# A change to a kernel

A Trainium2 kernel in raw Bass. Each change is traced through the code before it is run; then its result is given, and at the end why.

## The inputs

From the reference program:

~~~python
D_MODEL = 1024
BATCH = 1
SEQ = 128
DEPTH = 1
DEC_BATCH = 1
DEC_SEQ = 128
PAST_LEN = 128
GRID_W = 64
POOL_WIDTH = 512
POOL_GROUPS = 4
POOL_GROUP_DIM = POOL_WIDTH // POOL_GROUPS
POOL_WINDOWS = (2, 4, 8, 16)
RWKV_WIDTH = 512
RWKV_HEAD_SIZE = 64
RWKV_HEADS = RWKV_WIDTH // RWKV_HEAD_SIZE
DECAY_LORA = 64
AAA_LORA = 64
GATE_LORA = 128
N_EXPERTS = 32
TOP_K = 4
D_FF = 1024
SWIGLU_ALPHA = 1.702
SWIGLU_LIMIT = 7.0
RMS_EPS = 1e-6
GN_EPS = 1e-5 * RWKV_HEAD_SIZE
N_MOD = 6
OFF_R = POOL_WIDTH
OFF_MERGE = OFF_R + 3 * RWKV_WIDTH + 2 * DECAY_LORA + 2 * AAA_LORA + GATE_LORA
IN_COLS = OFF_MERGE + 2 * D_MODEL
SHIFT_COLS = OFF_MERGE - OFF_R
kernel_name = "pool_birwkv7_moe_prefix_dit"
~~~

The reference program's inputs, by name, type and shape:

~~~text
x_prompt: float32 [1, 128, 1024]
x_sample: float32 [1, 128, 1024]
state_fwd: float32 [1, 1, 8, 64, 64]
state_bwd: float32 [1, 1, 8, 64, 64]
c: float32 [1, 1024]
c_ctx: float32 [1024]
w_mod: float32 [1, 1024, 6144]
b_mod: float32 [1, 6144]
norm_mix_w: float32 [1, 1024]
w_in: float32 [1, 1024, 4480]
b_merge: float32 [1, 2048]
pool_w: float32 [1, 4, 128, 128]
pool_scale: float32 [1, 512]
w_pool_out: float32 [1, 512, 1024]
shift_mu: float32 [1, 1920]
decay_w0: float32 [1, 2, 512]
decay_w2: float32 [1, 2, 64, 512]
iclr_a0: float32 [1, 2, 512]
iclr_a2: float32 [1, 2, 64, 512]
gate_w2: float32 [1, 128, 512]
k_k: float32 [1, 512]
k_a: float32 [1, 512]
r_k: float32 [1, 8, 64]
ln_x_w: float32 [1, 512]
ln_x_b: float32 [1, 512]
w_rwkv_out: float32 [1, 512, 1024]
w_o: float32 [1, 1024, 1024]
norm_ffn_w: float32 [1, 1024]
router_w: float32 [1, 1024, 32]
router_b: float32 [1, 32]
expert_w_gu: float32 [1, 32, 1024, 2048]
expert_b_gu: float32 [1, 32, 2048]
expert_w_down: float32 [1, 32, 1024, 1024]
expert_b_down: float32 [1, 32, 1024]
norm_final_w: float32 [1024]
~~~

## The kernel

This version passes the check below. Parts that the changes do not touch are left out, as marked.

~~~python
import concourse.bass as bass
from concourse import mybir
from contextlib import ExitStack
F32 = mybir.dt.float32
I32 = mybir.dt.int32
U32 = mybir.dt.uint32
ALU = mybir.AluOpType
ACT = mybir.ActivationFunctionType
AX = mybir.AxisListType
P = 128
D = 1024
T = 128
NS = 2
TT = NS * T
KT = D // P
POOLW = 512
RW = 512
NT = RW // P
HS = 64
GRID_W = 64
RCOLS = 3 * RW + 3 * P
RTILES = RCOLS // P
OFF_M = POOLW + RCOLS
WINDOWS = (2, 4, 8, 16)
NE = 32
FF = 1024
SLOTS = 64
EXTRA = 16
ITEMS = NE + EXTRA + 1
DECAY = 0.6065306597126334
LIMIT = 7.0
ALPHA = 1.702
RMS_EPS = 1e-6
GN_EPS = 1e-5 * HS
RING = 12
FRING = 8
CW = 2048
GU_CHUNKS = KT
DN_CHUNKS = 4
def front_chunks():
    out = [("w_mod", 256 * i, 256) for i in range(8)]
    out += [("w_in", POOLW + 256 * i, 256) for i in range(RTILES // 2)] + [("w_in", OFF_M - P, P)]
    out += [("w_in", 0, 256), ("w_in", 256, 256)]
    out += [("w_mod", 2048 + 256 * i, 256) for i in range(16)]
    out += [("w_in", OFF_M + 256 * i, 256) for i in range(8)]
    out += [("w_pool_out", 512 * i, 512) for i in range(2)]
    out += [("w_rwkv_out", 512 * i, 512) for i in range(2)]
    out += [("w_o", 256 * i, 256) for i in range(4)]
    return out
MG = 4
MW = 256
CHUNKS = front_chunks()
NF = len(CHUNKS)
C_MODA, C_RWKV, C_POOL, C_MODB, C_MERGE, C_POUT, C_ROUT, C_WO = 0, 8, 16, 18, 34, 42, 44, 46
# ... lines 55 to 70 left out
def slot_of(c):
    return c % FRING if c < C_POUT else (6, 7, 0, 1, 4, 5, 2, 3)[c - C_POUT]
def freed(c):
    if c < C_POUT:
        return released(c - FRING)
    if c < C_WO:
        return released(C_MERGE + (c - C_POUT) + 4)
    return (("kq_mm", 4), ("kq_mm", 8), ("rout_used", KT), ("rout_used", KT))[c - C_WO]
USE = [sum(slot_of(b) == slot_of(c) for b in range(c + 1)) for c in range(NF)]
FRONT_USES = [sum(slot_of(c) == s for c in range(NF)) for s in range(RING)]
def trunk_kernel(nc, A, O, scratch):
    ctx = ExitStack()
    sems = {}
    def S(name):
        if name not in sems:
            sems[name] = ctx.enter_context(nc.semaphore(name))
        return sems[name]
    def sb(name, shape, dt=F32):
        return ctx.enter_context(nc.sbuf_tensor(name, shape, dt))
    ring = sb("ring", [P, RING, CW])
    ident = sb("ident", [P, P])
    ones = sb("ones", [P, P])
    upp = sb("upp", [P, P])
# ... lines 94 to 98 left out
    iota2 = sb("iota2", [P, P])
    eidx = sb("eidx", [P, P])
# ... lines 101 to 113 left out
    epsr = sb("epsr", [P, 1])
# ... lines 115 to 120 left out
    grow = rows_a[0:2 * NS * KT, :]
    x = sb("x", [P, NS, D])
    stat = sb("stat", [P, 8])
    hnT = sb("hnT", [P, KT, TT])
# ... lines 125 to 130 left out
    vt = sb("vt", [P, NS, RW])
# ... lines 132 to 134 left out
    gate = sb("gate", [P, NT, TT])
# ... lines 136 to 168 left out
    W_M, W_X, W_AT, W_XT = 0, 1, 2, 3
    def kqm(g):
        return ring[:, 8 + g, 0:1024].rearrange("p (i k t) -> p i k t", i=4, k=2)
# ... lines 172 to 177 left out
    x2t = bt[:].rearrange("p d s c t -> p (d s c t)").rearrange("p (s c) -> p s c", s=NS)
    xn2 = x2t
    ms = kt_[:].rearrange("p d s c t -> p (d s c t)").rearrange("p (m t) -> p m t", m=KT)
    gbc = pr[:, 0:8, :].rearrange("p m t -> p (m t)").rearrange("p (s c) -> p s c", s=NS)
    bgu = area[0:NE, 0:2048]
    bdn = area[0:NE, 2048:3072]
    rtw = sb("rtw", [P, KT, NE])
    rtb = sb("rtb", [1, NE])
    wbuf = area[:, 3072:4096]
    xg = gate[:].rearrange("p c t -> p (c t)")[:, 0:512].rearrange("p (k s) -> p k s", k=KT)
    gsb = gate[:].rearrange("p c t -> p (c t)")[:, 512:1024]
# ... lines 189 to 194 left out
    p2 = vt[:, 0, 0:256].rearrange("p (i s) -> p i s", i=NS)
    pw = vt[:, 0, 256:512].rearrange("p (i s) -> p i s", i=NS)
    sele = vt[0:NE, 1, 0:SLOTS]
    lg = sb("lg", [P, NS, NE])
    top8 = sb("top8", [P, NS, 8])
    idx8 = sb("idx8", [P, NS, 8], U32)
    idxf = sb("idxf", [P, NS, 8])
    tw = sb("tw", [P, NS, 4])
    twn = sb("twn", [P, NS, 4])
    sel = sb("sel", [P, NS, NE])
    comb = sb("comb", [P, NS, NE])
    oh = sb("oh", [P, NE])
    rank = sb("rank", [P, NS, NE])
    combT = vt[0:NE, 1, SLOTS:SLOTS + TT]
    cnt = sb("cnt", [NE, 8])
    fl = sb("fl", [NE, 3])
    posc = sb("posc", [NE, 3])
    oh16 = sb("oh16", [NE, 3, EXTRA])
    e16 = sb("e16", [NE, 2, EXTRA])
    item = sb("item", [1, ITEMS + 1], I32)
    base = sb("base", [P, ITEMS])
    fstat = sb("fstat", [P, 4])
    banks = [ctx.enter_context(nc.psum_tensor(f"bank{i}", [P, 512], F32)) for i in range(8)]
    def ring_in(c):
        _, _, n = CHUNKS[c]
        rt = min(KT, CW // n)
        return ring[:, slot_of(c), 0:rt * n].rearrange("p (k n) -> p k n", k=rt)
    def arrived(eng, c):
        eng.wait_ge(S(f"slot{slot_of(c)}_full"), 16 * USE[c])
    rwv = {n: A[n] for n in ("w_in", "w_mod", "w_pool_out", "w_rwkv_out", "w_o")}
    XB = [(0, 1), (2, 3)]
    PB = [banks[0], banks[5], banks[6], banks[7]]
    ZB = [0, 6, 1, 0]
    CB = [6, 2, 0]
    def unit_bank(u):
        return banks[5 + 2 * (u % 2)][:, 0:TT]
    FILL = [[("R", 0), ("R", 1), ("X", 0), ("X", 1)], [("R", 2)], [("R", 3), ("X", 2)], [("X", 3), ("M", 0), ("M", 1)],
            [("M", m) for m in range(2, 5)], [("M", m) for m in range(5, 7)], [("M", m) for m in range(7, 9)],
            [("M", m) for m in range(9, 16)]]
    AFTER = {n: i + 1 for names in (
        ("prmT", "xnT", "prbT", "pcnt", "pooled", "mixed", "gate", "norm", "vt", "s0", "inorm", "rk"),
        ("grow", "mean", "var", "istd", "xn2T", "logits", "x2", "rank", "combT", "pos", "list")) for i, n in enumerate(names)}
    IDENT, ZEROS, MASKS, LISTS = 1, 2, 3, 4
    NSTEP = 24
    BKSTEP = (7, 11)
    UNITS = [u for part in FILL for u in part]
    block = ctx.enter_context(nc.Block())
    @block.sync
    def _(sp):
        sp.dma_start(x[:, 0, :], A["x_prompt"][0]).then_inc(S("x_in"), 16)
        sp.dma_start(x[:, 1, :], A["x_sample"][0]).then_inc(S("x_in"), 16)
        def rows(dst, at, ap, n, s):
            sp.dma_start(dst[at:at + n, :], ap).then_inc(S(s), 16)
        def r128(ap):
            return ap.rearrange("(n p) -> n p", p=P)
        rows(rows_a, 0, r128(A["c_ctx"]), 8, "rows_a_in")
# ... lines 251 to 255 left out
        def chunk(c):
            name, c0, n = CHUNKS[c]
            if c >= FRING:
                name_, count = freed(c)
                sp.wait_ge(S(name_), count)
            src = rwv[name][0].rearrange("(k p) n -> p k n", p=P)[:, :, c0:c0 + n]
            sp.dma_start(ring_in(c), src).then_inc(S(f"slot{slot_of(c)}_full"), 16)
# ... lines 263 to 273 left out
        rows(rows_b, 47, r128(A["norm_final_w"]), 8, "rows_b_in")
        sp.wait_ge(S("consts_ready"), ZEROS)
        for d in range(2):
            sp.dma_start(w2[d][d * HS:(d + 1) * HS, :], A["decay_w2"][0, d]).then_inc(S("lora_in"), 16)
            sp.dma_start(a2[d][d * HS:(d + 1) * HS, :], A["iclr_a2"][0, d]).then_inc(S("lora_in"), 16)
        sp.dma_start(gw2, A["gate_w2"][0]).then_inc(S("lora_in"), 16)
        sp.dma_start(w0row[0:1, :, :], A["decay_w0"]).then_inc(S("lora_in"), 16)
        sp.dma_start(poolw, A["pool_w"][0].rearrange("g c d -> c g d")).then_inc(S("lora_in"), 16)
        for d, n in enumerate(("state_fwd", "state_bwd")):
            for q in range(NT):
                sp.dma_start(s0raw[:, d, q, :].rearrange("v (h k) -> v h k", h=2),
                             A[n][0, 0, 2 * q:2 * q + 2].rearrange("h v k -> v h k")).then_inc(S("state_in"), 16)
        sp.dma_start(rtw[:], A["router_w"][0].rearrange("(k p) e -> p k e", p=P)).then_inc(S("router_in"), 16)
        sp.dma_start(rtb[:], A["router_b"]).then_inc(S("router_in"), 16)
        for c in range(8, C_WO + 2):
            chunk(c)
        def expert_chunk(e, j):
            if j < GU_CHUNKS:
                src, dst = A["expert_w_gu"][0][bass.ds(e, 1), j * P:(j + 1) * P, :], ring[:, j, :]
                src = src.rearrange("o p n -> (o p) n")
            else:
                r = 2 * P * (j - GU_CHUNKS)
                src = A["expert_w_down"][0][bass.ds(e, 1), r:r + 2 * P, :].rearrange("o (i p) n -> p (o i) n", i=2)
                dst = ring[:, j, :].rearrange("p (i n) -> p i n", i=2)
            sp.dma_start(dst, src).then_inc(S(f"slot{j}_full"), 16)
        sp.wait_ge(S("y_mm"), 4)
        for j in range(FRING, RING):
            expert_chunk(0, j)
# ... lines 302 to 308 left out
        n_items = sp.value_load(item[0:1, ITEMS:ITEMS + 1], min_val=NE, max_val=NE + EXTRA)
# ... lines 310 to 319 left out
        def step(ins):
            n[0] += 1
            ins.then_inc(S("pool_step"), 1)
            pool.wait_ge(S("pool_step"), n[0])
        def signal(ins, name, count):
            ins.then_inc(S(name), 1)
            pool.wait_ge(S(name), count)
        def keep(dst, src, pattern, op, fill, b=0, cm=1):
            step(g.affine_select(out=dst, in_=src, compare_op=op, fill=fill, base=b, pattern=pattern,
                                 channel_multiplier=cm))
        def build_spread(n):
            step(g.memset(spread, 0.0))
            signal(g.affine_select(out=spread.rearrange("p q (h c) -> p q h c", h=2), in_=spread.rearrange("p q (h c) -> p q h c", h=2),
                                   compare_op=ALU.not_equal, fill=1.0, base=0, pattern=[[-2, NT], [-1, 2], [0, HS]],
                                   channel_multiplier=1), "spread_ready", n)
# ... lines 335 to 387 left out
        signal(g.tensor_scalar(thr3[:], iota2[:, 0:3], float(SLOTS), float(SLOTS), ALU.mult, ALU.add), "consts_ready", LISTS)
# ... lines 389 to 412 left out
    def _(pe):
        mm = nc.tensor.matmul
        tr = nc.tensor.transpose
# ... lines 416 to 424 left out
        def mod_rows(c0, out, done):
            for j in range(MG):
                arrived(pe, c0 + j)
            for k in range(KT):
                for j in range(MG):
                    last = mm(out[32 * j:32 * (j + 1), :], cpad[:, k, :], ring_in(c0 + j)[:, k, :], start=(k == 0), stop=(k == KT - 1))
            last.then_inc(S(done), 1)
        def mod_turn(rows, out, done):
            for h in range(2):
                last = tr(out[:, h * P:(h + 1) * P], rows[:, h * P:(h + 1) * P], ident[:])
            last.then_inc(S(done), 1)
# ... lines 436 to 515 left out
        MB = [banks[4], banks[2]]
# ... lines 517 to 567 left out
        def states_turn(j):
            for d in range(2):
                pe.wait_ge(S("bf_ready"), 2 * j + d + 1)
                if j:
                    pe.wait_ge(S("bk_ready"), d + 1)
                else:
                    pe.wait_ge(S("grow_ready"), 1)
                for q in range(NT):
                    last = tr(banks[6 + d][:, q * P:(q + 1) * P], bfin[:, d, q, :], ident[:])
                last.then_inc(S("bk_done"), 1)
# ... lines 578 to 598 left out
            def m(k):
                g, n = k % 4, NSTEP * s + k
                if k < 4:
                    pe.wait_ge(S("a_evac"), 4 * s + g + 1)
                    pe.wait_ge(S("xa_ready"), 4 * s + g + 1)
                else:
                    pe.wait_ge(S("x_upd"), n - 4 + 1)
                if n >= 2:
                    pe.wait_ge(S("m_evac"), n - 1)
                for i in range(4):
                    last = mm(banks[4 + k % 2][:, i * T:(i + 1) * T], work[:, g, W_AT, i, :], work[:, g, W_X, i, :], start=True, stop=True)
                last.then_inc(S("m_mm"), 1)
# ... lines 611 to 660 left out
            def u(j):
                tp, d = j // 2, j % 2
                g, n = 2 * d + tp, 4 * s + j
                pe.wait_ge(S("z_evac"), n + 1)
                if n:
                    pe.wait_ge(S("u_evac"), n)
                if n and d == 0:
                    pe.wait_ge(S("y_evac"), n // 2)
                for i in range(4):
                    last = mm(banks[5][:, i * T:(i + 1) * T], work[:, g, W_XT, i, :], zs[:, d, i % 2, :, :].rearrange("p h v -> p (h v)"),
                              start=True, stop=True)
                last.then_inc(S("u_mm"), 1)
# ... lines 673 to 703 left out
        def branch(c0, src, done, tiles):
            for m in tiles:
                c = c0 + m // 4
                arrived(pe, c)
                if c0 == C_ROUT and m < 4:
                    pe.wait_ge(S("pout_used"), m + 5)
                elif m >= 4:
                    pe.wait_ge(S("rout_used" if c0 == C_ROUT else "pout_used"), m - 3)
                for k in range(4):
                    last = mm(banks[m % 4][:, 0:TT], ring_in(c)[:, k, (m % 4) * P:(m % 4 + 1) * P], src[:, k, :],
                              start=(k == 0), stop=(k == 3))
                last.then_inc(S(done), 1)
# ... lines 716 to 740 left out
        for s in range(NS):
            pe.wait_ge(S("xn2_ready"), s + 1)
            for k in range(KT):
                last = tr(banks[k // 2][:, (k % 2) * TT + s * T:(k % 2) * TT + (s + 1) * T], xn2[:, s, k * P:(k + 1) * P], ident[:])
        last.then_inc(S("late_mm"), 1)
        pe.wait_ge(S("hn2_ready"), 2)
        pe.wait_ge(S("router_in"), 32)
        for s in range(NS):
            for k in range(KT):
                mm(banks[5][:, s * NE:(s + 1) * NE], hnT[:, k, s * T:(s + 1) * T], rtw[:, k, :], start=(k == 0), stop=False)
            last = mm(banks[5][:, s * NE:(s + 1) * NE], ones[0:1, :], rtb[:], start=False, stop=True)
        last.then_inc(S("late_mm"), 1)
        for s in range(NS):
            for k in range(KT):
                last = tr(banks[2 * s + k // 4][:, (k % 4) * P:(k % 4 + 1) * P], hnT[:, k, s * T:(s + 1) * T], ident[:])
        last.then_inc(S("late_mm"), 1)
        pe.wait_ge(S("sel_done"), 1)
        mm(banks[6][:, 0:NE], upp[:], sel[:, 0, :], start=True, stop=True)
        mm(banks[6][:, NE:2 * NE], upp[:], sel[:, 1, :], start=True, stop=False)
        mm(banks[6][:, NE:2 * NE], ones[:], sel[:, 0, :], start=False, stop=True)
        for s in range(NS):
            last = mm(banks[6][0:NE, 64:65], sel[:, s, :], ones[:, 0:1], start=(s == 0), stop=(s == 1))
        last.then_inc(S("late_mm"), 1)
        for s in range(NS):
            last = tr(banks[7][0:NE, s * T:(s + 1) * T], comb[:, s, :], ident[:])
        last.then_inc(S("late_mm"), 1)
        pe.wait_ge(S("extra_ready"), 1)
        mm(banks[6][0:NE, 65:66], upp[0:NE, 0:NE], cnt[:, 1:2], start=True, stop=True)
        mm(banks[6][:, 66:67], ones[0:NE, :], cnt[:, 1:2], start=True, stop=True).then_inc(S("late_mm"), 1)
        pe.wait_ge(S("e16_ready"), 1)
        mm(banks[6][:, 96:96 + EXTRA], eidx[0:NE, :], e16[:, 0, :], start=True, stop=True)
        mm(banks[6][:, 128:128 + EXTRA], ones[0:NE, :], e16[:, 1, :], start=True, stop=True).then_inc(S("late_mm"), 1)
        def gather():
            for k in range(KT):
                for s in range(NS):
                    last = mm(banks[6][:, k * SLOTS:(k + 1) * SLOTS], x2t[:, s, k * P:(k + 1) * P], p2[:, s, 0:SLOTS],
                              start=(s == 0), stop=(s == NS - 1))
            last.then_inc(S("gathered"), 1)
        pe.wait_ge(S("items_ready"), 1)
        n_items = pe.value_load(item[0:1, ITEMS:ITEMS + 1], min_val=NE, max_val=NE + EXTRA)
        pe.wait_ge(S("x2_ready"), 4)
        pe.wait_ge(S("combT_ready"), 1)
        pe.wait_ge(S("bdn_in"), 16)
        for s in range(NS):
            for h in range(2):
                mm(banks[2 * s + h][:, :], combT[:, s * T:(s + 1) * T], bdn[:, h * 512:(h + 1) * 512], start=True, stop=True)
        pe.wait_ge(S("sel_ready"), 1)
        gather()
        pe.wait_ge(S("bgu_in"), 16)
        with pe.Fori(0, n_items) as it:
            G, L = banks[4], banks[5]
            pe.wait_ge(S("xg_ready"), it + 1)
            pe.wait_ge(S("sele_ready"), it + 1)
            for h in range(2):
                r = slice(h * SLOTS, (h + 1) * SLOTS)
                mm(G[r, :], sele, bgu[:, h * 512:(h + 1) * 512], start=True, stop=False)
                mm(L[r, :], sele, bgu[:, FF + h * 512:FF + (h + 1) * 512], start=True, stop=False)
            for j in range(GU_CHUNKS):
# ... lines 799 to 803 left out
                last.then_inc(S("chunk_used"), 1)
            pe.wait_ge(S("sel_ready"), it + 2)
            gather()
            pe.wait_ge(S("pw_ready"), it + 1)
# ... lines 808 to 827 left out
                for h in range(2):
                    r = slice(h * SLOTS, (h + 1) * SLOTS)
                    last = mm(banks[2 * s + h][:, :], pwt[r, s, :], ysb[r, :], start=False, stop=True, skip_group_check=True)
            last.then_inc(S("scattered"), 1)
    @block.scalar
    def _(act):
        af = nc.scalar.activation
        act.wait_ge(S("x_in"), 32)
        act.wait_ge(S("consts_ready"), IDENT)
        for s in range(NS):
            af(junk[:, s, :], x[:, s, :], ACT.Square, accum_out=stat[:, s:s + 1]).then_inc(S("sq_done"), 1)
        act.wait_ge(S("sq_done"), 2)
        af(stat[:, 2:4], stat[:, 0:2], ACT.Sqrt, bias=epsr[:], scale=1.0 / D).then_inc(S("rms1_ready"), 1)
        act.wait_ge(S("prm_ready"), 1)
        af(csig[:].rearrange("p s k -> p (s k)"), prm[:, 0:16], ACT.Sigmoid).then_inc(S("csig_ready"), 1)
        for g in range(2):
            act.wait_ge(S("moda_mm"), g + 1)
            af(mrow_a[:, g, :], unit_bank(g), ACT.Copy).then_inc(S("mrow_ready"), 1)
        act.wait_ge(S("front_mm"), AFTER["xnT"])
        act.wait_ge(S("moda_ready"), 1)
        for k in range(4):
# ... lines 849 to 908 left out
        def mask_heads(dst, src, s, name):
            for h in range(2):
                for d in range(2):
                    last = af(dst[:, d, :, h, :], src[:, d, s, :, :], ACT.Copy, scale=hm[:, h:h + 1])
            last.then_inc(S(name), 1)
# ... lines 914 to 919 left out
        def own_unit_bank(ps, h):
            return ps[:, h * 2 * T:(h + 1) * 2 * T].rearrange("p (q c) -> p q c", q=2)[:, :, h * HS:(h + 1) * HS]
        def z_out(n):
            act.wait_ge(S("z_mm"), n + 1)
            if n >= 2:
                act.wait_ge(S("u_mm"), n - 1)
            for h in range(2):
                last = af(zs[:, n % 2, :, h, :], own_unit_bank(banks[4], h), ACT.Copy, scale=-1.0)
            last.then_inc(S("z_evac"), 1)
        def u_out(n):
            tp, d = (n // 2) % 2, n % 2
            act.wait_ge(S("u_mm"), n + 1)
            for h in range(2):
                last = af(us[:, 2 * d + tp, :, h, :], own_unit_bank(banks[5], h), ACT.Copy)
            last.then_inc(S("u_evac"), 1)
        for s in range(NS):
            for unit, j in ((z_out, 0), (u_out, 0), (z_out, 1), (u_out, 1), (z_out, 2), (z_out, 3), (u_out, 2), (u_out, 3)):
                unit(4 * s + j)
            if s == 0:
# ... lines 939 to 947 left out
                for dd in range(2):
                    for h in range(2):
                        act.dma_start(O[2 + dd][0, 0].rearrange("(q h) v k -> h v q k", h=2)[h],
                                      so[h * HS:(h + 1) * HS, dd * NT:(dd + 1) * NT, :]).then_inc(S("stored"), 16)
        act.wait_ge(S("late_mm"), AFTER["var"])
        act.wait_ge(S("y_evac"), 4)
        af(hst, banks[5][0:8, 0:TT], ACT.Sqrt, bias=epsg[0:8, :], scale=1.0 / HS).then_inc(S("gstd_ready"), 1)
        act.wait_ge(S("wo_used"), 8)
        for s in range(NS):
            af(x2t[:, s, :], x[:, s, :], ACT.Square, accum_out=stat[:, 4 + s:5 + s]).then_inc(S("sq_done"), 1)
        act.wait_ge(S("sq_done"), 4)
        af(stat[:, 6:8], stat[:, 4:6], ACT.Sqrt, bias=epsr[:], scale=1.0 / D).then_inc(S("rms2_ready"), 1)
        act.wait_ge(S("late_mm"), AFTER["xn2T"])
        act.wait_ge(S("gcol_ready"), 1)
        for k in range(4):
            for s in range(NS):
                o = (k % 2) * TT + s * T
                last = af(hnT[:, k, s * T:(s + 1) * T], banks[k // 2][:, o:o + T], ACT.Identity,
                          bias=modb[:, 1, k, s:s + 1], scale=modb[:, 2, k, s:s + 1])
        last.then_inc(S("hn2_ready"), 1)
        act.wait_ge(S("late_mm"), AFTER["x2"])
        for j in range(2):
            af(x2t[:, 0, j * 512:(j + 1) * 512], banks[j][:, :], ACT.Copy).then_inc(S("x2_ready"), 1)
        act.wait_ge(S("top_ready"), 1)
        for s in range(NS):
            last = af(tw[:, s, :], top8[:, s, 0:4], ACT.Exp, bias=fstat[:, s:s + 1])
        last.then_inc(S("exp_ready"), 1)
        act.wait_ge(S("late_mm"), AFTER["combT"])
        af(combT, banks[7][0:NE, 0:TT], ACT.Copy).then_inc(S("combT_ready"), 1)
        act.wait_ge(S("items_ready"), 1)
        n_items = act.value_load(item[0:1, ITEMS:ITEMS + 1], min_val=NE, max_val=NE + EXTRA)
        def gathered_out(n):
            act.wait_ge(S("gathered"), n)
            af(xg.rearrange("p k s -> p (k s)"), banks[6][:, :], ACT.Copy).then_inc(S("xg_ready"), 1)
        gathered_out(1)
        with act.Fori(0, n_items) as it:
            act.wait_ge(S("g_ready"), it + 1)
            af(sgb, gsb, ACT.Sigmoid, scale=ALPHA).then_inc(S("sg_ready"), 1)
            gathered_out(it + 2)
            act.wait_ge(S("pwt_done"), it + 1)
            af(pwt.rearrange("p s t -> p (s t)"), banks[7][:, 0:TT], ACT.Copy).then_inc(S("pwt_ready"), 1)
            act.wait_ge(S("chunk_used"), it * RING + RING)
            af(ysb, banks[4][:, :], ACT.Copy).then_inc(S("ysb_ready"), 1)
        act.wait_ge(S("res_ready"), 1)
        for s in range(NS):
            af(hnT[:, 4 * s:4 * s + 4, :].rearrange("p k t -> p (k t)"), x[:, s, :], ACT.Square, accum_out=fstat[:, s:s + 1]).then_inc(S("sq_done"), 1)
        act.wait_ge(S("sq_done"), 6)
        af(fstat[:, 2:4], fstat[:, 0:2], ACT.Sqrt, bias=epsr[:], scale=1.0 / D).then_inc(S("rms3_ready"), 1)
        for s in range(NS):
            act.wait_ge(S("out_ready"), s + 1)
            act.dma_start(O[s][0], x[:, s, :]).then_inc(S("stored"), 16)
    @block.vector
    def _(dve):
        v = nc.vector
        MUL, ADD, SUB = ALU.mult, ALU.add, ALU.subtract
        n = [0]
        def step(ins):
            n[0] += 1
            ins.then_inc(S("dve_step"), 1)
        def sync():
            dve.wait_ge(S("dve_step"), n[0])
        def own(ins):
            step(ins)
            sync()
        def last_of(name, count):
            dve.wait_ge(S(name), count)
        def bc(ap, m):
            return ap.unsqueeze(1).to_broadcast([P, m, ap.shape[-1]])
        def col(ap, m):
            return ap.unsqueeze(2).to_broadcast([P, ap.shape[-1], m])
# ... lines 1018 to 1074 left out
            def add(dst, src, j):
                return v.scalar_tensor_tensor(dst, src, mu[:, j, ct:ct + 1], dst, MUL, ADD)
# ... lines 1077 to 1166 left out
        def states_turn(j):
            src = (bt, kt_)[j]
            for d in range(2):
                if j:
                    dve.wait_ge(S("bk_done"), d + 1)
                v.tensor_tensor(bfin[:, d, :, :], src[:, d, 0, :, :], col(fin[:, d, :], T), MUL).then_inc(S("bf_ready"), 1)
            for d in range(2):
                dve.wait_ge(S("bk_done"), 2 * j + d + 1)
                v.tensor_copy(bkt[:, j, d, :], banks[6 + d][:, :]).then_inc(S("bk_ready"), 1)
        def b4(i):
            return banks[i][:].rearrange("p (i t) -> p i t", i=4)
# ... lines 1178 to 1187 left out
            def m_out(k):
                n = NSTEP * s + k
                dve.wait_ge(S("m_mm"), n + 1)
                v.tensor_tensor(work[:, k % 4, W_M, :, :], b4(4 + k % 2), bc(lvl[:, 1 + k // 4, (k % 4) // 2, :], 4), MUL).then_inc(S("m_evac"), 1)
            def x_out(k):
                g, n = k % 4, NSTEP * s + k
                dve.wait_ge(S("x_mm"), n + 1)
                if k >= 4:
                    last_of("x_upd", n - 4 + 1)
                bx, bxt = XB[k % 2]
                if k < NSTEP - 4:
                    step(v.tensor_tensor(work[:, g, W_X, :, :], work[:, g, W_X, :, :], b4(bx), SUB))
                v.tensor_tensor(work[:, g, W_XT, :, :], work[:, g, W_XT, :, :], b4(bxt), SUB).then_inc(S("x_upd"), 1)
# ... lines 1201 to 1210 left out
            def kq_out(j):
                tp, d = j // 2, j % 2
                g = 2 * d + tp
                dve.wait_ge(S("kq_mm"), 4 * s + j + 1)
                for i in range(2):
                    step(v.tensor_tensor(kqm(g)[:, 2 * i:2 * i + 2, :, :].rearrange("p i k t -> p i (k t)"),
                                         banks[2 * (j % 2) + i][:].rearrange("p (i c) -> p i c", i=2),
                                         bc(mqr[:, d, :, :].rearrange("p k t -> p (k t)"), 2), MUL))
                v.tensor_tensor(work[:, g, W_AT, :, :], b4(6 + j % 2), bc(mqr[:, d, 1, :], 4), MUL).then_inc(S("kq_evac"), 1)
            def y_out(tp):
                dve.wait_ge(S("y_mm"), 2 * s + tp + 1)
                v.tensor_tensor(kk[:, 2 * tp:2 * tp + 2, s * T:(s + 1) * T], banks[5][:, 0:2 * T].rearrange("p (q t) -> p q t", q=2),
                                corr[:, 2 * tp:2 * tp + 2, s * T:(s + 1) * T], ADD).then_inc(S("y_evac"), 1)
# ... lines 1224 to 1227 left out
        def pair(ap, j):
            return ap[:, 2 * j:2 * j + 2, :].rearrange("p c t -> p (c t)")
# ... lines 1230 to 1236 left out
        def merge_pool(m):
            dve.wait_ge(S("pout_mm"), m + 1)
            v.tensor_tensor(ms[:, m, :], merge[:, m, :], banks[m % 4][:, 0:TT], MUL).then_inc(S("pout_used"), 1)
# ... lines 1240 to 1268 left out
        for s in range(NS):
            v.tensor_scalar(xn2[:, s, :], x[:, s, :], stat[:, 4 + s:5 + s], None, MUL).then_inc(S("xn2_ready"), 1)
        dve.wait_ge(S("late_mm"), AFTER["xn2T"])
        last_of("gcol_ready", 1)
        for k in range(4, KT):
            for s in range(NS):
                o = (k % 2) * TT + s * T
                last = v.tensor_scalar(hnT[:, k, s * T:(s + 1) * T], banks[k // 2][:, o:o + T], modb[:, 2, k, s:s + 1],
                                       modb[:, 1, k, s:s + 1], MUL, ADD)
        last.then_inc(S("hn2_ready"), 1)
        dve.wait_ge(S("late_mm"), AFTER["logits"])
        own(v.tensor_copy(lg[:].rearrange("p s e -> p (s e)"), banks[5][:, 0:NS * NE]))
        for s in range(NS):
            own(v.max(top8[:, s, :], lg[:, s, :]))
            own(v.max_index(idx8[:, s, :], top8[:, s, :], lg[:, s, :]))
        step(v.tensor_copy(idxf[:], idx8[:]))
        v.tensor_scalar(fstat[:, 0:2], top8[:, :, 0], -1.0, None, MUL).then_inc(S("top_ready"), 1)
        dve.wait_ge(S("late_mm"), AFTER["x2"])
        for j in range(2):
            v.tensor_copy(x2t[:, 1, j * 512:(j + 1) * 512], banks[2 + j][:, :]).then_inc(S("x2_ready"), 1)
        dve.wait_ge(S("exp_ready"), 1)
        own(v.reduce_sum(fstat[:, 2:4], tw[:], axis=AX.X))
        own(v.reciprocal(fstat[:, 2:4], fstat[:, 2:4]))
        for s in range(NS):
            own(v.tensor_scalar(twn[:, s, :], tw[:, s, :], fstat[:, 2 + s:3 + s], None, MUL))
        dve.wait_ge(S("consts_ready"), LISTS)
        for s in range(NS):
            for j in range(4):
                d0, d1 = (sel[:, s, :], comb[:, s, :]) if j == 0 else (oh[:], lg[:, s, :])
                step(v.tensor_scalar(d0, iota2[:, 0:NE], idxf[:, s, j:j + 1], None, ALU.is_equal))
                own(v.tensor_scalar(d1, iota2[:, 0:NE], idxf[:, s, j:j + 1], twn[:, s, j:j + 1], ALU.is_equal, MUL))
                if j:
                    step(v.tensor_tensor(sel[:, s, :], sel[:, s, :], oh[:], ADD))
                    own(v.tensor_tensor(comb[:, s, :], comb[:, s, :], lg[:, s, :], ADD))
        v.tensor_copy(oh[:], sel[:, 0, :]).then_inc(S("sel_done"), 1)
        dve.wait_ge(S("late_mm"), AFTER["rank"])
        own(v.scalar_tensor_tensor(rank[:], banks[6][:, 0:2 * NE].rearrange("p (s e) -> p s e", s=NS), 1.0, sel[:], ADD, MUL))
        step(v.tensor_scalar(rank[:], rank[:], -1.0, None, ADD))
        own(v.tensor_copy(cnt[:, 0:1], banks[6][0:NE, 64:65]))
        own(v.tensor_scalar(fl[:], thr3[0:NE, :], cnt[:, 0:1], None, ALU.is_lt))
        v.reduce_sum(cnt[:, 1:2], fl[:], axis=AX.X).then_inc(S("extra_ready"), 1)
        dve.wait_ge(S("late_mm"), AFTER["pos"])
        own(v.tensor_copy(cnt[:, 2:3], banks[6][0:NE, 65:66]))
        own(v.tensor_scalar(posc[:], iota3[0:NE, :], cnt[:, 2:3], None, ADD))
        for c in range(3):
            own(v.tensor_scalar(oh16[:, c, :], iota2[0:NE, 0:EXTRA], posc[:, c:c + 1], fl[:, c:c + 1], ALU.is_equal, MUL))
# ... lines 1315 to 1317 left out
        own(v.scalar_tensor_tensor(e16[:, 1, :], oh16[:, 2, :], 3.0, e16[:, 1, :], MUL, ADD))
        v.tensor_scalar(e16[:, 1, :], e16[:, 1, :], float(SLOTS), None, MUL).then_inc(S("e16_ready"), 1)
        dve.wait_ge(S("late_mm"), AFTER["list"])
        step(v.tensor_copy(item[0:1, NE:NE + EXTRA], banks[6][0:1, 96:96 + EXTRA]))
        step(v.tensor_copy(base[:, NE:NE + EXTRA], banks[6][:, 128:128 + EXTRA]))
        own(v.tensor_scalar(item[0:1, ITEMS:ITEMS + 1], banks[6][0:1, 66:67], float(NE), None, ADD))
        def choose(n, e):
            for s in range(NS):
                last = v.tensor_scalar(p2[:, s, :], iota2[:], base[:, bass.ds(n, 1)], rank[:, s, bass.ds(e, 1)], ADD, ALU.is_equal)
            last.then_inc(S("sel_ready"), 1)
        def expert_row(e):
            v.tensor_copy(sele, ident[0:NE, bass.ds(e, 1)].to_broadcast([NE, SLOTS])).then_inc(S("sele_ready"), 1)
        v.tensor_copy(oh[:], sel[:, 0, :]).then_inc(S("items_ready"), 1)
        dve.wait_ge(S("items_ready"), 1)
        n_items = dve.value_load(item[0:1, ITEMS:ITEMS + 1], min_val=NE, max_val=NE + EXTRA)
        dve.wait_ge(S("late_mm"), AFTER["combT"])
        choose(0, 0)
        expert_row(0)
        with dve.Fori(0, n_items) as it:
            e = dve.value_load(item[0:1, bass.ds(it, 1)], min_val=0, max_val=NE - 1)
            nxt = dve.value_load(item[0:1, bass.ds(it + 1, 1)], min_val=0, max_val=NE - 1)
            dve.wait_ge(S("sel_ready"), it + 1)
            for s in range(NS):
                last = v.tensor_scalar(pw[:, s, :], p2[:, s, :], comb[:, s, bass.ds(e, 1)], None, MUL)
# ... lines 1342 to 1345 left out
            dve.wait_ge(S("chunk_used"), it * RING + GU_CHUNKS)
            v.tensor_scalar(gsb, banks[4][:, :], LIMIT, None, ALU.min).then_inc(S("g_ready"), 1)
            v.tensor_scalar(lcb, banks[5][:, :], LIMIT, -LIMIT, ALU.min, ALU.max).then_inc(S("lin_done"), 1)
            expert_row(nxt)
            dve.wait_ge(S("lin_done"), it + 1)
# ... lines 1351 to 1353 left out
            v.tensor_tensor(act_, lcb, sgb, MUL).then_inc(S("act_ready"), 1)
            dve.wait_ge(S("actT_done"), it + 1)
            v.tensor_copy(actT.rearrange("p j h s -> p (j h s)"), banks[5][:, :]).then_inc(S("actT_ready"), 1)
        dve.wait_ge(S("scattered"), n_items)
        dve.wait_ge(S("gbc_in"), 64)
        dve.wait_ge(S("wfin_in"), 16)
        for s in range(NS):
            for h in range(2):
                cs = slice(512 * h, 512 * h + 512)
                step(v.tensor_tensor(gbc[:, s, cs], gbc[:, s, cs], banks[2 * s + h][:, :], MUL))
        sync()
        v.tensor_tensor(x[:], x[:], gbc, ADD).then_inc(S("res_ready"), 1)
        last_of("res_ready", 1)
        dve.wait_ge(S("rms3_ready"), 1)
        own(v.reciprocal(fstat[:, 2:4], fstat[:, 2:4]))
        for s in range(NS):
            v.scalar_tensor_tensor(x[:, s, :], x[:, s, :], fstat[:, 2 + s:3 + s], wbuf, MUL, MUL).then_inc(S("out_ready"), 1)
    return ctx
_INS = ['x_prompt', 'x_sample', 'state_fwd', 'state_bwd', 'c', 'c_ctx', 'w_mod', 'b_mod', 'norm_mix_w', 'w_in', 'b_merge',
        'pool_w', 'pool_scale', 'w_pool_out', 'shift_mu', 'decay_w0', 'decay_w2', 'iclr_a0', 'iclr_a2', 'gate_w2',
        'k_k', 'k_a', 'r_k', 'ln_x_w', 'ln_x_b', 'w_rwkv_out', 'w_o', 'norm_ffn_w', 'router_w', 'router_b',
        'expert_w_gu', 'expert_b_gu', 'expert_w_down', 'expert_b_down', 'norm_final_w']
_OUTS = [(1, 128, 1024), (1, 128, 1024), (1, 1, 8, 64, 64), (1, 1, 8, 64, 64)]
def kernel(**inputs):
# ... lines 1378 to 1381 left out
    arrays, A = {}, {}
    for name in _INS:
        a = np.ascontiguousarray(inputs[name])
        arrays[f"in_{name}"] = a
        A[name] = nc.dram_tensor(f"in_{name}", a.shape, mybir.dt.from_np(a.dtype), kind="ExternalInput").ap()
    outs = [nc.dram_tensor(f"out_{i}", s, F32, kind="ExternalOutput").ap() for i, s in enumerate(_OUTS)]
    scratch = nc.dram_tensor("gate_rows", (2, NS, D), F32, kind="Internal").ap()
# ... lines 1389 to 1393 left out
~~~

## The check

Each version is built for the chip and then run in the instruction-level simulator with its race detector on. The run must end, and the outputs must be finite and agree with the reference within bounds. A version can fail by a data race, a semaphore race, a deadlock, NaN or inf, wrong values, a read of memory that it has not written, or a refusal by the build. The simulator fills memory that was never written with NaN and refuses most reads of bytes that still belong to an earlier tile. The race detector takes semaphore waits and drains, with what follows from them, as order. Queue order serves between TensorE's matmuls and transposes, except in the row-tile case below; on another engine it does not order a compute instruction's write after an earlier compute instruction's read, whatever the distance. It also counts as data races, when nothing orders them, two engines on one PSUM bank and 32-partition quadrant, reads included; two matmuls from different row tiles of one tiling mode into one bank and quadrant; and two Pool instructions in which different Q7 cores both read or both write the same 16 partitions, the cores being counted from each operand's start partition. A wait on an engine's compute instruction covers its earlier compute instructions. Most reads of SBUF or PSUM bytes last written under another tensor's name are refused, padding included.

## Change 1, to the kernel above

~~~diff
--- before.py
+++ after.py
@@ -182,7 +182,7 @@
     bgu = area[0:NE, 0:2048]
     bdn = area[0:NE, 2048:3072]
     rtw = sb("rtw", [P, KT, NE])
-    rtb = sb("rtb", [1, NE])
+    rtb = sb("rtb", [NE, 1])
     wbuf = area[:, 3072:4096]
     xg = gate[:].rearrange("p c t -> p (c t)")[:, 0:512].rearrange("p (k s) -> p k s", k=KT)
     gsb = gate[:].rearrange("p c t -> p (c t)")[:, 512:1024]
@@ -203,8 +203,12 @@
     twn = sb("twn", [P, NS, 4])
     sel = sb("sel", [P, NS, NE])
     comb = sb("comb", [P, NS, NE])
-    oh = sb("oh", [P, NE])
+    tick = sb("tick", [P, 1])
     rank = sb("rank", [P, NS, NE])
+    lgT = vt[0:NE, 1, SLOTS:SLOTS + TT]
+    gf = gate[:].rearrange("p c t -> p (c t)")
+    oh4 = gf[:, 512:768].rearrange("p (s j e) -> p s j e", s=NS, j=4)
+    cw4 = gf[:, 768:1024].rearrange("p (s j e) -> p s j e", s=NS, j=4)
     combT = vt[0:NE, 1, SLOTS:SLOTS + TT]
     cnt = sb("cnt", [NE, 8])
     fl = sb("fl", [NE, 3])
@@ -233,7 +237,7 @@
             [("M", m) for m in range(9, 16)]]
     AFTER = {n: i + 1 for names in (
         ("prmT", "xnT", "prbT", "pcnt", "pooled", "mixed", "gate", "norm", "vt", "s0", "inorm", "rk"),
-        ("grow", "mean", "var", "istd", "xn2T", "logits", "x2", "rank", "combT", "pos", "list")) for i, n in enumerate(names)}
+        ("grow", "mean", "var", "istd", "xn2T", "logits", "lg", "x2", "rank", "combT", "pos", "list")) for i, n in enumerate(names)}
     IDENT, ZEROS, MASKS, LISTS = 1, 2, 3, 4
     NSTEP = 24
     BKSTEP = (7, 11)
@@ -284,7 +288,7 @@
                 sp.dma_start(s0raw[:, d, q, :].rearrange("v (h k) -> v h k", h=2),
                              A[n][0, 0, 2 * q:2 * q + 2].rearrange("h v k -> v h k")).then_inc(S("state_in"), 16)
         sp.dma_start(rtw[:], A["router_w"][0].rearrange("(k p) e -> p k e", p=P)).then_inc(S("router_in"), 16)
-        sp.dma_start(rtb[:], A["router_b"]).then_inc(S("router_in"), 16)
+        sp.dma_start(rtb[:], A["router_b"].rearrange("o e -> e o")).then_inc(S("router_in"), 16)
         for c in range(8, C_WO + 2):
             chunk(c)
         def expert_chunk(e, j):
@@ -745,47 +749,50 @@
         last.then_inc(S("late_mm"), 1)
         pe.wait_ge(S("hn2_ready"), 2)
         pe.wait_ge(S("router_in"), 32)
-        for s in range(NS):
-            for k in range(KT):
-                mm(banks[5][:, s * NE:(s + 1) * NE], hnT[:, k, s * T:(s + 1) * T], rtw[:, k, :], start=(k == 0), stop=False)
-            last = mm(banks[5][:, s * NE:(s + 1) * NE], ones[0:1, :], rtb[:], start=False, stop=True)
+        for k in range(KT):
+            last = mm(banks[5][0:NE, 0:TT], rtw[:, k, :], hnT[:, k, :], start=(k == 0), stop=(k == KT - 1))
         last.then_inc(S("late_mm"), 1)
         for s in range(NS):
             for k in range(KT):
                 last = tr(banks[2 * s + k // 4][:, (k % 4) * P:(k % 4 + 1) * P], hnT[:, k, s * T:(s + 1) * T], ident[:])
+            if s == 0:
+                pe.wait_ge(S("lgT_ready"), 1)
+                for st in range(NS):
+                    lg_last = tr(banks[6][:, 256 + st * NE:256 + (st + 1) * NE], lgT[:, st * T:(st + 1) * T], ident[0:NE, 0:NE])
+                lg_last.then_inc(S("late_mm"), 1)
         last.then_inc(S("late_mm"), 1)
         pe.wait_ge(S("sel_done"), 1)
-        mm(banks[6][:, 0:NE], upp[:], sel[:, 0, :], start=True, stop=True)
-        mm(banks[6][:, NE:2 * NE], upp[:], sel[:, 1, :], start=True, stop=False)
-        mm(banks[6][:, NE:2 * NE], ones[:], sel[:, 0, :], start=False, stop=True)
+        mm(banks[6][:, 0:2 * NE], upp[:], sel[:].rearrange("p s e -> p (s e)"), start=True, stop=True)
+        mm(banks[6][:, NE:2 * NE], ones[:], sel[:, 0, :], start=False, stop=True, skip_group_check=True)
         for s in range(NS):
             last = mm(banks[6][0:NE, 64:65], sel[:, s, :], ones[:, 0:1], start=(s == 0), stop=(s == 1))
         last.then_inc(S("late_mm"), 1)
+        pe.wait_ge(S("comb_ready"), 1)
         for s in range(NS):
             last = tr(banks[7][0:NE, s * T:(s + 1) * T], comb[:, s, :], ident[:])
         last.then_inc(S("late_mm"), 1)
         pe.wait_ge(S("extra_ready"), 1)
-        mm(banks[6][0:NE, 65:66], upp[0:NE, 0:NE], cnt[:, 1:2], start=True, stop=True)
-        mm(banks[6][:, 66:67], ones[0:NE, :], cnt[:, 1:2], start=True, stop=True).then_inc(S("late_mm"), 1)
+        mm(banks[5][0:NE, 65:66], upp[0:NE, 0:NE], cnt[:, 1:2], start=True, stop=True)
+        mm(banks[5][:, 66:67], ones[0:NE, :], cnt[:, 1:2], start=True, stop=True).then_inc(S("late_mm"), 1)
         pe.wait_ge(S("e16_ready"), 1)
-        mm(banks[6][:, 96:96 + EXTRA], eidx[0:NE, :], e16[:, 0, :], start=True, stop=True)
-        mm(banks[6][:, 128:128 + EXTRA], ones[0:NE, :], e16[:, 1, :], start=True, stop=True).then_inc(S("late_mm"), 1)
+        mm(banks[5][:, 96:96 + EXTRA], eidx[0:NE, :], e16[:, 0, :], start=True, stop=True)
+        mm(banks[5][:, 128:128 + EXTRA], ones[0:NE, :], e16[:, 1, :], start=True, stop=True).then_inc(S("late_mm"), 1)
         def gather():
             for k in range(KT):
                 for s in range(NS):
                     last = mm(banks[6][:, k * SLOTS:(k + 1) * SLOTS], x2t[:, s, k * P:(k + 1) * P], p2[:, s, 0:SLOTS],
                               start=(s == 0), stop=(s == NS - 1))
             last.then_inc(S("gathered"), 1)
+        pe.wait_ge(S("x2_ready"), 4)
+        pe.wait_ge(S("sel_ready"), 1)
+        gather()
+        pe.wait_ge(S("combT_ready"), 1)
+        pe.wait_ge(S("bdn_in"), 16)
+        for s in range(NS):
+            for h in range(2):
+                mm(banks[2 * s + h][:, :], combT[:, s * T:(s + 1) * T], bdn[:, h * 512:(h + 1) * 512], start=True, stop=True)
         pe.wait_ge(S("items_ready"), 1)
         n_items = pe.value_load(item[0:1, ITEMS:ITEMS + 1], min_val=NE, max_val=NE + EXTRA)
-        pe.wait_ge(S("x2_ready"), 4)
-        pe.wait_ge(S("combT_ready"), 1)
-        pe.wait_ge(S("bdn_in"), 16)
-        for s in range(NS):
-            for h in range(2):
-                mm(banks[2 * s + h][:, :], combT[:, s * T:(s + 1) * T], bdn[:, h * 512:(h + 1) * 512], start=True, stop=True)
-        pe.wait_ge(S("sel_ready"), 1)
-        gather()
         pe.wait_ge(S("bgu_in"), 16)
         with pe.Fori(0, n_items) as it:
             G, L = banks[4], banks[5]
@@ -828,7 +835,7 @@
                 for h in range(2):
                     r = slice(h * SLOTS, (h + 1) * SLOTS)
                     last = mm(banks[2 * s + h][:, :], pwt[r, s, :], ysb[r, :], start=False, stop=True, skip_group_check=True)
-            last.then_inc(S("scattered"), 1)
+                last.then_inc(S(("scattered_ctx", "scattered_lat")[s]), 1)
     @block.scalar
     def _(act):
         af = nc.scalar.activation
@@ -965,21 +972,24 @@
                 last = af(hnT[:, k, s * T:(s + 1) * T], banks[k // 2][:, o:o + T], ACT.Identity,
                           bias=modb[:, 1, k, s:s + 1], scale=modb[:, 2, k, s:s + 1])
         last.then_inc(S("hn2_ready"), 1)
+        act.wait_ge(S("late_mm"), AFTER["logits"])
+        af(lgT, banks[5][0:NE, 0:TT], ACT.Identity, bias=rtb[:, 0:1]).then_inc(S("lgT_ready"), 1)
         act.wait_ge(S("late_mm"), AFTER["x2"])
-        for j in range(2):
-            af(x2t[:, 0, j * 512:(j + 1) * 512], banks[j][:, :], ACT.Copy).then_inc(S("x2_ready"), 1)
+        af(x2t[:, 0, 0:512], banks[0][:, :], ACT.Copy).then_inc(S("x2_ready"), 1)
         act.wait_ge(S("top_ready"), 1)
         for s in range(NS):
             last = af(tw[:, s, :], top8[:, s, 0:4], ACT.Exp, bias=fstat[:, s:s + 1])
         last.then_inc(S("exp_ready"), 1)
+        for j in range(1, 4):
+            af(x2t[:, j // 2, (j % 2) * 512:(j % 2 + 1) * 512], banks[j][:, :], ACT.Copy).then_inc(S("x2_ready"), 1)
         act.wait_ge(S("late_mm"), AFTER["combT"])
         af(combT, banks[7][0:NE, 0:TT], ACT.Copy).then_inc(S("combT_ready"), 1)
-        act.wait_ge(S("items_ready"), 1)
-        n_items = act.value_load(item[0:1, ITEMS:ITEMS + 1], min_val=NE, max_val=NE + EXTRA)
         def gathered_out(n):
             act.wait_ge(S("gathered"), n)
             af(xg.rearrange("p k s -> p (k s)"), banks[6][:, :], ACT.Copy).then_inc(S("xg_ready"), 1)
         gathered_out(1)
+        act.wait_ge(S("items_ready"), 1)
+        n_items = act.value_load(item[0:1, ITEMS:ITEMS + 1], min_val=NE, max_val=NE + EXTRA)
         with act.Fori(0, n_items) as it:
             act.wait_ge(S("g_ready"), it + 1)
             af(sgb, gsb, ACT.Sigmoid, scale=ALPHA).then_inc(S("sg_ready"), 1)
@@ -988,11 +998,11 @@
             af(pwt.rearrange("p s t -> p (s t)"), banks[7][:, 0:TT], ACT.Copy).then_inc(S("pwt_ready"), 1)
             act.wait_ge(S("chunk_used"), it * RING + RING)
             af(ysb, banks[4][:, :], ACT.Copy).then_inc(S("ysb_ready"), 1)
-        act.wait_ge(S("res_ready"), 1)
-        for s in range(NS):
+        for s in range(NS):
+            act.wait_ge(S("res_ready"), s + 1)
             af(hnT[:, 4 * s:4 * s + 4, :].rearrange("p k t -> p (k t)"), x[:, s, :], ACT.Square, accum_out=fstat[:, s:s + 1]).then_inc(S("sq_done"), 1)
-        act.wait_ge(S("sq_done"), 6)
-        af(fstat[:, 2:4], fstat[:, 0:2], ACT.Sqrt, bias=epsr[:], scale=1.0 / D).then_inc(S("rms3_ready"), 1)
+            act.wait_ge(S("sq_done"), 5 + s)
+            af(fstat[:, 2 + s:3 + s], fstat[:, s:s + 1], ACT.Sqrt, bias=epsr[:], scale=1.0 / D).then_inc(S("rms3_ready"), 1)
         for s in range(NS):
             act.wait_ge(S("out_ready"), s + 1)
             act.dma_start(O[s][0], x[:, s, :]).then_inc(S("stored"), 16)
@@ -1276,39 +1286,45 @@
                 last = v.tensor_scalar(hnT[:, k, s * T:(s + 1) * T], banks[k // 2][:, o:o + T], modb[:, 2, k, s:s + 1],
                                        modb[:, 1, k, s:s + 1], MUL, ADD)
         last.then_inc(S("hn2_ready"), 1)
-        dve.wait_ge(S("late_mm"), AFTER["logits"])
-        own(v.tensor_copy(lg[:].rearrange("p s e -> p (s e)"), banks[5][:, 0:NS * NE]))
-        for s in range(NS):
-            own(v.max(top8[:, s, :], lg[:, s, :]))
-            own(v.max_index(idx8[:, s, :], top8[:, s, :], lg[:, s, :]))
-        step(v.tensor_copy(idxf[:], idx8[:]))
+        def choose(n, e):
+            for s in range(NS):
+                last = v.tensor_scalar(p2[:, s, :], iota2[:], base[:, bass.ds(n, 1)], rank[:, s, bass.ds(e, 1)], ADD, ALU.is_equal)
+            last.then_inc(S("sel_ready"), 1)
+        def expert_row(e):
+            v.tensor_copy(sele, ident[0:NE, bass.ds(e, 1)].to_broadcast([NE, SLOTS])).then_inc(S("sele_ready"), 1)
+        dve.wait_ge(S("late_mm"), AFTER["lg"])
+        own(v.tensor_copy(lg[:].rearrange("p s e -> p (s e)"), banks[6][:, 256:256 + NS * NE]))
+        for s in range(NS):
+            step(v.max(top8[:, s, :], lg[:, s, :]))
+        sync()
         v.tensor_scalar(fstat[:, 0:2], top8[:, :, 0], -1.0, None, MUL).then_inc(S("top_ready"), 1)
-        dve.wait_ge(S("late_mm"), AFTER["x2"])
-        for j in range(2):
-            v.tensor_copy(x2t[:, 1, j * 512:(j + 1) * 512], banks[2 + j][:, :]).then_inc(S("x2_ready"), 1)
+        for s in range(NS):
+            step(v.max_index(idx8[:, s, :], top8[:, s, :], lg[:, s, :]))
+        sync()
+        own(v.tensor_copy(idxf[:], idx8[:]))
+        dve.wait_ge(S("consts_ready"), LISTS)
+        def over_choices(ap):
+            return ap.unsqueeze(3).to_broadcast([P, NS, 4, NE])
+        iot = iota2[:, 0:NE].unsqueeze(1).unsqueeze(1).to_broadcast([P, NS, 4, NE])
+        own(v.tensor_tensor(oh4, iot, over_choices(idxf[:, :, 0:4]), ALU.is_equal))
+        v.reduce_sum(sel[:], oh4.rearrange("p s j e -> p s e j"), axis=AX.X).then_inc(S("sel_done"), 1)
         dve.wait_ge(S("exp_ready"), 1)
         own(v.reduce_sum(fstat[:, 2:4], tw[:], axis=AX.X))
         own(v.reciprocal(fstat[:, 2:4], fstat[:, 2:4]))
-        for s in range(NS):
-            own(v.tensor_scalar(twn[:, s, :], tw[:, s, :], fstat[:, 2 + s:3 + s], None, MUL))
-        dve.wait_ge(S("consts_ready"), LISTS)
-        for s in range(NS):
-            for j in range(4):
-                d0, d1 = (sel[:, s, :], comb[:, s, :]) if j == 0 else (oh[:], lg[:, s, :])
-                step(v.tensor_scalar(d0, iota2[:, 0:NE], idxf[:, s, j:j + 1], None, ALU.is_equal))
-                own(v.tensor_scalar(d1, iota2[:, 0:NE], idxf[:, s, j:j + 1], twn[:, s, j:j + 1], ALU.is_equal, MUL))
-                if j:
-                    step(v.tensor_tensor(sel[:, s, :], sel[:, s, :], oh[:], ADD))
-                    own(v.tensor_tensor(comb[:, s, :], comb[:, s, :], lg[:, s, :], ADD))
-        v.tensor_copy(oh[:], sel[:, 0, :]).then_inc(S("sel_done"), 1)
+        own(v.tensor_tensor(twn[:], tw[:], fstat[:, 2:4].unsqueeze(2).to_broadcast([P, NS, 4]), MUL))
+        own(v.tensor_tensor(cw4, oh4, over_choices(twn[:]), MUL))
+        v.reduce_sum(comb[:], cw4.rearrange("p s j e -> p s e j"), axis=AX.X).then_inc(S("comb_ready"), 1)
+        last_of("sel_done", 1)
         dve.wait_ge(S("late_mm"), AFTER["rank"])
         own(v.scalar_tensor_tensor(rank[:], banks[6][:, 0:2 * NE].rearrange("p (s e) -> p s e", s=NS), 1.0, sel[:], ADD, MUL))
-        step(v.tensor_scalar(rank[:], rank[:], -1.0, None, ADD))
+        own(v.tensor_scalar(rank[:], rank[:], -1.0, None, ADD))
+        choose(0, 0)
+        expert_row(0)
         own(v.tensor_copy(cnt[:, 0:1], banks[6][0:NE, 64:65]))
         own(v.tensor_scalar(fl[:], thr3[0:NE, :], cnt[:, 0:1], None, ALU.is_lt))
         v.reduce_sum(cnt[:, 1:2], fl[:], axis=AX.X).then_inc(S("extra_ready"), 1)
         dve.wait_ge(S("late_mm"), AFTER["pos"])
-        own(v.tensor_copy(cnt[:, 2:3], banks[6][0:NE, 65:66]))
+        own(v.tensor_copy(cnt[:, 2:3], banks[5][0:NE, 65:66]))
         own(v.tensor_scalar(posc[:], iota3[0:NE, :], cnt[:, 2:3], None, ADD))
         for c in range(3):
             own(v.tensor_scalar(oh16[:, c, :], iota2[0:NE, 0:EXTRA], posc[:, c:c + 1], fl[:, c:c + 1], ALU.is_equal, MUL))
@@ -1318,21 +1334,12 @@
         own(v.scalar_tensor_tensor(e16[:, 1, :], oh16[:, 2, :], 3.0, e16[:, 1, :], MUL, ADD))
         v.tensor_scalar(e16[:, 1, :], e16[:, 1, :], float(SLOTS), None, MUL).then_inc(S("e16_ready"), 1)
         dve.wait_ge(S("late_mm"), AFTER["list"])
-        step(v.tensor_copy(item[0:1, NE:NE + EXTRA], banks[6][0:1, 96:96 + EXTRA]))
-        step(v.tensor_copy(base[:, NE:NE + EXTRA], banks[6][:, 128:128 + EXTRA]))
-        own(v.tensor_scalar(item[0:1, ITEMS:ITEMS + 1], banks[6][0:1, 66:67], float(NE), None, ADD))
-        def choose(n, e):
-            for s in range(NS):
-                last = v.tensor_scalar(p2[:, s, :], iota2[:], base[:, bass.ds(n, 1)], rank[:, s, bass.ds(e, 1)], ADD, ALU.is_equal)
-            last.then_inc(S("sel_ready"), 1)
-        def expert_row(e):
-            v.tensor_copy(sele, ident[0:NE, bass.ds(e, 1)].to_broadcast([NE, SLOTS])).then_inc(S("sele_ready"), 1)
-        v.tensor_copy(oh[:], sel[:, 0, :]).then_inc(S("items_ready"), 1)
+        step(v.tensor_copy(item[0:1, NE:NE + EXTRA], banks[5][0:1, 96:96 + EXTRA]))
+        step(v.tensor_copy(base[:, NE:NE + EXTRA], banks[5][:, 128:128 + EXTRA]))
+        own(v.tensor_scalar(item[0:1, ITEMS:ITEMS + 1], banks[5][0:1, 66:67], float(NE), None, ADD))
+        v.tensor_copy(tick[:], ones[:, 0:1]).then_inc(S("items_ready"), 1)
         dve.wait_ge(S("items_ready"), 1)
         n_items = dve.value_load(item[0:1, ITEMS:ITEMS + 1], min_val=NE, max_val=NE + EXTRA)
-        dve.wait_ge(S("late_mm"), AFTER["combT"])
-        choose(0, 0)
-        expert_row(0)
         with dve.Fori(0, n_items) as it:
             e = dve.value_load(item[0:1, bass.ds(it, 1)], min_val=0, max_val=NE - 1)
             nxt = dve.value_load(item[0:1, bass.ds(it + 1, 1)], min_val=0, max_val=NE - 1)
@@ -1354,19 +1361,19 @@
             v.tensor_tensor(act_, lcb, sgb, MUL).then_inc(S("act_ready"), 1)
             dve.wait_ge(S("actT_done"), it + 1)
             v.tensor_copy(actT.rearrange("p j h s -> p (j h s)"), banks[5][:, :]).then_inc(S("actT_ready"), 1)
-        dve.wait_ge(S("scattered"), n_items)
         dve.wait_ge(S("gbc_in"), 64)
         dve.wait_ge(S("wfin_in"), 16)
         for s in range(NS):
+            dve.wait_ge(S(("scattered_ctx", "scattered_lat")[s]), n_items)
             for h in range(2):
                 cs = slice(512 * h, 512 * h + 512)
                 step(v.tensor_tensor(gbc[:, s, cs], gbc[:, s, cs], banks[2 * s + h][:, :], MUL))
-        sync()
-        v.tensor_tensor(x[:], x[:], gbc, ADD).then_inc(S("res_ready"), 1)
-        last_of("res_ready", 1)
-        dve.wait_ge(S("rms3_ready"), 1)
-        own(v.reciprocal(fstat[:, 2:4], fstat[:, 2:4]))
-        for s in range(NS):
+            sync()
+            v.tensor_tensor(x[:, s, :], x[:, s, :], gbc[:, s, :], ADD).then_inc(S("res_ready"), 1)
+        for s in range(NS):
+            dve.wait_ge(S("rms3_ready"), s + 1)
+            own(v.reciprocal(fstat[:, 2 + s:3 + s], fstat[:, 2 + s:3 + s]))
+            last_of("res_ready", s + 1)
             v.scalar_tensor_tensor(x[:, s, :], x[:, s, :], fstat[:, 2 + s:3 + s], wbuf, MUL, MUL).then_inc(S("out_ready"), 1)
     return ctx
 _INS = ['x_prompt', 'x_sample', 'state_fwd', 'state_bwd', 'c', 'c_ctx', 'w_mod', 'b_mod', 'norm_mix_w', 'w_in', 'b_merge',
~~~

### Trace

1. Hunks, in order.
- `rtb` goes from [1, NE] to [NE, 1]; its DMA source becomes "o e -> e o".
- `oh` is dropped and `tick` [P,1] added; `lgT` aliases `combT` in `vt`; `oh4`/`cw4` lie in `gate` words 512:1024, under `gsb`.
- "lg" enters the `late_mm` list.
- PE: logits transposed into `banks[5][0:NE, 0:TT]`; new transposes into bank 6 columns 256:320; rank matmuls merged; pos/list move to bank 5; the first `gather()` precedes the bias matmuls and `items_ready`; `scattered` splits in two.
- ACT: `lgT` evacuation, `x2t` copies moved around Exp, `items_ready` wait later, tail per stream.
- DVE: top-k vectorised, `choose(0,0)`/`expert_row(0)` earlier, bank 5 reads, tail per stream.

2. `rtb`. 32 partitions, one word each, legal as an ACT bias for an output on partitions 0:32. ACT has no wait of its own on `router_in`; PE waits `router_in` 32, then increments `late_mm` for logits, and ACT waits `AFTER["logits"]`. The order is transitive. The source's last dimension has size 1, so each descriptor moves 4 bytes: slow, not wrong. Space shrinks.

3. `late_mm` counts. grow 1, mean 2, var 3, istd 4, xn2T 5, logits 6, lg 7, x2 8, rank 9, combT 10, pos 11, list 12. PE's issue order is logits, lg (inside s == 0), x2, rank, combT, pos, list. It matches, and only PE increments in the printed lines.

4. Is there a wait cycle at the head? PE waits `lgT_ready` with logits already signalled; ACT needs only count 6. DVE waits 7, signals `top_ready`. ACT waits 8 (x2), copies bank 0, waits `top_ready`, gives `exp_ready`. DVE gives `sel_done` before waiting `exp_ready`, then `comb_ready`, then waits 9. PE needs `sel_done` for 9 and `comb_ready` for 10. No cycle.

5. Logits values. `rtw[:, k, :]` is K=128, M=32; `hnT[:, k, :]` is N=256; the output is [32, 256], one bank. Bias per expert is per partition. Transposing `lgT[:, st*T:...]` [32,128] with `ident[0:32,0:32]` yields [128,32]; DVE copies columns 256:320 into `lg`. Correct.

6. Bank 6. Could PE's rank matmul meet DVE's `lg` copy? That copy is `own`, ahead of `sel_done`, which PE awaits. Rank: one start=True over 0:64, then start=False over 32:64 with `ones` and `sel[:, 0]`. The Trainium skill's PSUM page says a matmul without the first flag adds where the bit is set, and the first matmul set 0:64. The later start at column 64 clears bits, not data. Correct sums.

7. Does early `sel_ready` let `gather()` overwrite bank 6 while DVE still reads column 64? `choose(0, 0)` signals before `own(v.tensor_copy(cnt[:, 0:1], banks[6]...))`. PE, however, passes `extra_ready` and `e16_ready` first, both issued after that waited copy. Closed. ACT reads bank 6 after `gathered` 1; the next gather follows `xg_ready` it+1.

8. Bank 5. ACT's logits read ends at `lgT_ready`, awaited by PE before the pos matmuls. DVE reads column 65 after 11; PE writes 96:144 only after `e16_ready`. Column 66 keeps its data though bits are cleared. DVE's final reads precede `items_ready`, awaited before the loop writes L. Closed.

9. Banks 0 to 3. x2 transposes put s, half into bank 2*s + k//4; ACT's j = 1, 2, 3 goes to `x2t[:, j // 2, (j % 2) * 512...]`: (0,1), (1,0), (1,1). Four increments in all. PE waits `x2_ready` 4 before both gather and bias matmuls. `xn2` bytes under `x2t[:, 1]` were read by PE before count 5.

10. Top-k. `max` on both streams, `sync()`, then `max_index`, `sync()`, `idxf`. `oh4` operands are [P,2,4,32]: three free dimensions, strides 0,0,1 for iota and 8,1,0 for `idxf`. The operand page lists three 3-D patterns for this layout, the partition being carried apart, so it fits. The reduction over j of "p s e j" gives `sel`, and with `twn` gives `comb`, as the old sums did. `iota2` is covered by `consts_ready` LISTS. Both SBUF inputs start at partition 0.

11. Does `gsb` overwrite `cw4` or `oh4` too soon? `comb_ready` is awaited by PE before combT; DVE waits pos, which follows in PE order. `oh4` is read by `sel_done`'s instruction, awaited, and by the `own` cw4 product. All are within tensor `gate`. The RWKV readers of `gate` are partly left out; their product must reach PE before the xn2 stage, on the printed chain.

12. `lgT` against `combT`: ACT rewrites those bytes after count 10, past PE's transposes. `sele` holds columns 0:64, `lgT` 64:320: disjoint. `p2` is in `vt[:, 0]`. `base[:, 0]` comes from a left-out line; the old first `choose(0,0)` read it behind the same LISTS wait.

13. `choose(0, 0)` now needs complete `rank`: the -1 operation became `own`. `last_of("sel_done", 1)` covers `sel`. The item write before `items_ready` is closed by the `own` on `ITEMS`, whose count includes the two steps before it. ACT's and PE's `value_load` still follow `items_ready`.

14. Tail. `scattered_ctx` reaches n_items while PE may still write banks 2, 3; DVE reads only 0, 1 for s=0. `sync()` precedes each add. ACT Square s=0 waits `res_ready` 1; `sq_done` counts 5 then 6 after four earlier. DVE rewrites `x[:, 0]` after `rms3_ready` 1, past that Square, and after `res_ready` 1. `fstat` columns are disjoint between streams. DVE issues both adds before waiting on `rms3_ready`, so ACT's `res_ready` 2 is met.

15. Does anything still wait on `scattered`? No printed line does. `pwt` reuse is closed by `pwt_done` and `ysb` by `chunk_used`, both later in PE order than the previous scatter. Loop and SP lines are partly left out.

16. Forecast: nothing printed fails. The riskiest access is the early gather on bank 6, closed by PE's waits on `extra_ready` and `e16_ready`; the residue is unseen readers of `gate`, `vt` and `scattered`. A pass is expected.

Verdict before the run: it passes the check (chance of passing: 85 in 100).

### Result

The version passed the check.

## Why change 1 passed

A near version failed with a data race:

~~~text
PsumBankConflict: PSUM bank conflict (core 0): PE WRITE(bank6) and the earlier DVE READ(bank6) both use PSUM bank 6, partitions 0-31, and nothing orders them: the earlier instruction is DVE instruction #491 and engine PE is only synchronized with DVE instructions through #490.
Prior Instruction I-3946 : DVE TensorCopy wait:S[late_mm]>=6 out=[dt.float32@lg_set:[[64, 128], [1, 64]]] in=[dt.float32@bank6_set+256:[[512, 128], [1, 64]]]  update:S[dve_step]++1
[cut]
~~~

From that version to this one:

~~~diff
--- before.py
+++ after.py
@@ -836,5 +836,5 @@
                     r = slice(h * SLOTS, (h + 1) * SLOTS)
                     last = mm(banks[2 * s + h][:, :], pwt[r, s, :], ysb[r, :], start=False, stop=True, skip_group_check=True)
-                last.then_inc(S("scattered"), 1)
+                last.then_inc(S(("scattered_ctx", "scattered_lat")[s]), 1)
     @block.scalar
     def _(act):
@@ -1293,5 +1293,5 @@
         def expert_row(e):
             v.tensor_copy(sele, ident[0:NE, bass.ds(e, 1)].to_broadcast([NE, SLOTS])).then_inc(S("sele_ready"), 1)
-        dve.wait_ge(S("late_mm"), AFTER["logits"])
+        dve.wait_ge(S("late_mm"), AFTER["lg"])
         own(v.tensor_copy(lg[:].rearrange("p s e -> p (s e)"), banks[6][:, 256:256 + NS * NE]))
         for s in range(NS):
@@ -1365,5 +1365,5 @@
         dve.wait_ge(S("wfin_in"), 16)
         for s in range(NS):
-            dve.wait_ge(S("scattered"), n_items * NS + (s + 1 - NS))
+            dve.wait_ge(S(("scattered_ctx", "scattered_lat")[s]), n_items)
             for h in range(2):
                 cs = slice(512 * h, 512 * h + 512)
~~~

The easiest place to break is the new hand-over of logits through bank 6. PE transposes `lgT` into columns 256:320, and DVE copies them into `lg`. PE's increment order makes logits 6 and lg 7, and `dve.wait_ge(S("late_mm"), AFTER["lg"])` holds the copy until the transposes complete. Afterwards `own` on that copy, followed by `sel_done`, orders the read before the rank matmuls write the same bank.

The near version waited for `AFTER["logits"]`. The message shows exactly this: the TensorCopy from bank 6 into `lg_set` carries `late_mm>=6`. Count 6 comes from the logits matmuls in bank 5. The transposes still need `lgT_ready` from ACT, so the copy could run first. PE is synchronized with DVE only through #490, while the copy is #491. The PE write is not named; it is likely the `lgT` transposes, since the rank matmuls wait for `sel_done`, which follows the copy.

The deciding rule comes from the message and the check: two engines on one PSUM bank and 32-partition quadrant need an order, reads included. On a chip the copy could also take what bank 6 held before the transposes (not run). The `scattered` split is not tied to this message.

The trace in hindsight. The forecast was right. Steps 3 and 4 hold the deciding facts: lg is count 7, and "DVE waits 7". Step 6 then covers the other direction, the copy ahead of `sel_done`. No step sets the bank 6 transposes against the DVE copy as a question, and step 16 names the early gather as the riskiest access instead.



Step 11 on earlier readers of `gate`, step 12 on `base[:, 0]`, and step 15 on loop and SP lines rested partly on left-out code. The pass settles those doubts for the checker's run only.

To carry over. When a result gains an extra stage that moves it to another PSUM bank, check that its reader waits for the count of the stage that writes the new bank, not the earlier stage's count.
